# A change to a kernel

A Trainium2 kernel in raw Bass. Each change is traced through the code before it is run; then its result is given, and at the end why.

## The inputs

From the reference program:

~~~python
D_MODEL = 1024
BATCH = 1
SEQ = 256
DEPTH = 2
HEAD_DIM = 64
A_HEADS = 8
A_KV_HEADS = 2
A_WIDTH = A_HEADS * HEAD_DIM
A_KV_WIDTH = A_KV_HEADS * HEAD_DIM
IDX_HEADS = 4
IDX_DIM = 64
IDX_SCALE = (IDX_HEADS * IDX_DIM) ** -0.5
TOPK_MAX = 256
POOL_WINDOWS = (2, 4, 8, 16)
POOL_GROUP = 128
POOL_WIDTH = POOL_GROUP * len(POOL_WINDOWS)
EVEN_MIX_WIDTH = A_WIDTH + POOL_WIDTH
EVEN_IN_COLS = A_WIDTH + 2 * A_KV_WIDTH + IDX_HEADS * IDX_DIM + IDX_DIM + IDX_HEADS + POOL_WIDTH
C_HEADS = 16
C_WIDTH = C_HEADS * HEAD_DIM
D_FF = -(-8 * D_MODEL // (3 * 256)) * 256
N_EVEN = (DEPTH + 1) // 2
N_ODD = DEPTH // 2
Q_BLOCK = 128
EPS = 1e-6
DEPTH_2 = 1
RET_HEADS = 4
RET_DK = 128
RET_DV = 256
RET_CHUNK = 128
ROPE_BASE = 10000.0
MOBA_HEADS = 8
MOBA_DH = 64
MOBA_BLOCK = 256
MOBA_TOPK = 3
MOBA_QBLOCK = 64
FFN_HIDDEN = ((8 * D_MODEL + 3 * 256 - 1) // (3 * 256)) * 256
RET_QK = RET_HEADS * RET_DK
RET_V = RET_HEADS * RET_DV
MOBA_W = MOBA_HEADS * MOBA_DH
RMS_EPS = 1e-6
def setup_inputs(seed=0):
    out = dict(first_inputs(seed))
    for name, value in second_inputs(seed + 1).items():
        if name != "x":
            out[name + "_2"] = value
    return out
def setup_inputs(seed=0):
    import zlib
    import numpy as np
    out = dict(_drawn_inputs(seed))
    spreads = {}
    factors = {'ev_q_norm_g': 5.926,
     'ev_k_norm_g': 5.84,
     'norm1_w_2': 6.104,
     'q_norm_w_2': 8.0,
     'k_norm_w_2': 8.0,
     'norm2_w_2': 5.477}
    for name, (base, spread) in spreads.items():
        noise = np.random.default_rng([zlib.crc32(name.encode()), seed]).standard_normal(out[name].shape)
        drawn = base * np.exp(spread * noise) if base else spread * noise
        out[name] = __import__('jax').numpy.asarray(drawn.astype(out[name].dtype))
    for name, factor in factors.items():
        out[name] = (out[name] * factor).astype(out[name].dtype)
    return out
~~~

## The kernel

This version passes the check below. Parts that the changes do not touch are left out, as marked.

~~~python
from contextlib import ExitStack
import concourse.bass as bass
from concourse import mybir
import numpy as np
F32 = mybir.dt.float32
F32R = mybir.dt.float32r
ALU = mybir.AluOpType
ACT = mybir.ActivationFunctionType
AX_X = mybir.AxisListType.X
P = 128
SEQ = 256
NT = SEQ // P
D = 1024
KD = D // P
# ... lines 15 to 26 left out
RET_SCALE = 128 ** -0.5
# ... lines 28 to 35 left out
XT_BANKS = ((6, 7), (2, 3))
# ... lines 37 to 97 left out
def program(nc, x, norm_mix_g, norm_ffn_g, ev_w_in, ev_w_out, ev_q_norm_g, ev_k_norm_g, ev_pool_w,
# ... lines 99 to 125 left out
    U_QKV = [add_wide(od_w_qkv[0], 1024 * part + 512 * half)
             for part, half in ((0, 0), (1, 0), (0, 1), (1, 1), (2, 0), (2, 1))]
# ... lines 128 to 141 left out
    NORM_G = [norm_mix_g[0], norm_ffn_g[0], norm_mix_g[1], norm_ffn_g[1], norm1_w_2[0], None, norm2_w_2[0]]
    NORMS = [k for k in range(7) if NORM_G[k] is not None]
    FFN_NORM = (1, 3, 6)
    with ExitStack() as ctx:
        def sb(name, shape, dt=F32):
            return ctx.enter_context(nc.sbuf_tensor(name, shape, dt))
        def sem(name):
            return ctx.enter_context(nc.semaphore(name))
        raw = sb("raw", [P, RING, UNIT])
        high = sb("high", [P, RING, UNIT], F32R)
        low = sb("low", [P, RING, UNIT], F32R)
        xs = sb("xs", [P, NT, D])
        xn = sb("xn", [P, NT, D])
        xh = sb("xh", [P, KD, SEQ], F32R)
        xl = sb("xl", [P, KD, SEQ], F32R)
        mh = sb("mh", [P, KD, SEQ], F32R)
        ml = sb("ml", [P, KD, SEQ], F32R)
        gains = sb("gains", [P, D])
        gh = sb("gh", [P, 2, 2, SEQ], F32R)
        gl = sb("gl", [P, 2, 2, SEQ], F32R)
        arena = sb("arena", [P, 14 * 1024])
        DECAY_AT = CONST_COLS["decay"][0]
        cst = sb("cst", [P, DECAY_AT])
        identr = sb("identr", [P, P], F32R)
        selbias = sb("selbias", [P, TRI], F32R)
        poolw = sb("poolw", [P, 4, P])
        small = sb("small", [P, 256])
        psum = ctx.enter_context(nc.psum_tensor("psum", [P, 8, 512], F32))
# ... lines 170 to 172 left out
        ident = const("ident")
# ... lines 174 to 186 left out
        row_sum = small[:, 198:202].rearrange("p (b t) -> p b t", t=NT)
        row_inv = small[:, 202:206].rearrange("p (b t) -> p b t", t=NT)
        top8 = small[:, 206:214]
        idx_w = small[:, 214:222].rearrange("p (t h) -> p t h", t=NT)
        gn_mv = small[:, 222:238].rearrange("p (t h s) -> p t h s", t=NT, h=RET_HEADS)
# ... lines 192 to 200 stand in the diff
            return rstd[:, 2 * k + t:2 * k + t + 1]
        class Carve:
            def __init__(self, at=0):
                self.at = at
            def __call__(self, n):
                self.at += n
                assert self.at <= 14 * 1024, self.at
                return arena[:, self.at - n:self.at]
# ... lines 209 to 216 left out
        f_x = XT2.rearrange("p (k n) -> p k n", k=KD)
        f_C12, f_C22, f_C21, f_half = xn[:, 0, 0:512], xn[:, 0, 512:1024], xn[:, 1, 0:512], xn[:, 1, 512:512 + FC]
# ... lines 219 to 223 left out
        e_kw = take(SEQ)[0:KI_COLS, :]
        e_vqi = blocks(take(NT * 384), NT)
        e_kn = blocks(take(NT * SEQ), NT)
        e_qn = blocks(take(NT * 512), NT)
        e_kiT = take(SEQ)
        e_kT = blocks(take(2 * SEQ), 2)
        e_qiT = blocks(take(2 * SEQ), 2)
        e_qT = blocks(take(4 * SEQ), 4)
        e_u = blocks(take(NT * 512), NT)
        e_pm = blocks(take(4 * SEQ), 4)
        e_rel = take(NT * 4 * SEQ).rearrange("p (t h k) -> p t h k", t=NT, h=IDX_HEADS)
        e_score = take(SEQ)
        e_hit = take(SEQ)
# ... lines 237 to 239 left out
        o_qT = take(8 * SEQ).rearrange("p (f j t) -> p f j t", f=2, j=4)
        o_kT = take(8 * SEQ).rearrange("p (f j t) -> p f j t", f=2, j=4)
# ... lines 242 to 260 left out
        r_tok = xn[:, :, :].rearrange("p t (b n) -> p b t n", b=2)
        r_half = m_sq
        r_a = blocks(take(RET_HEADS * TRI), RET_HEADS)
        m_probsT = (probsT, r_a[:, 0:2, :])
        m_probs = (probs, r_a[:, 2:4, :])
        r_o = xn
        ident_in, masks_in, bands_in, rope_in = sem("ident_in"), sem("masks_in"), sem("bands_in"), sem("rope_in")
# ... lines 268 to 274 stand in the diff
        landed = [sem(f"landed{i}") for i in range(RING)]
        high_ready, low_ready, unit_used = sem("high_ready"), sem("low_ready"), sem("unit_used")
        masks_ready = sem("masks_ready")
        half_ready = sem("half_ready")
        q_gain_ready = sem("q_gain_ready")
        sumsq_ready, msq_ready, rstd_ready = sem("sumsq_ready"), sem("msq_ready"), sem("rstd_ready")
        xn_ready, xT_ready, xh_ready, xl_ready = sem("xn_ready"), sem("xT_ready"), sem("xh_ready"), sem("xl_ready")
        x_added = sem("x_added")
# ... lines 283 to 320 left out
        def bank(b, c0=0, c1=512):
            return psum[:, b, c0:c1]
        def t_bank(a, j):
            return M_LB[j % 2][0] if a else PT_BANK
        def pv_out(a, j, rows):
            return psum[rows, t_bank(a, j):t_bank(a, j) + NT, TRI:512]
        def probs_of(a, j):
            return m_probs[j % 2] if a else probs
# ... lines 329 to 336 stand in the diff
        wide_chunks = [(U_KVQI, 0, [(vqi_copied, 2), (head_normed, 2)]),
                       (U_POOL, 1, [(u_copied, 2)]), (U_Q, 0, [(head_normed, 4)])]
        wide_chunks += [(u, c % 2 if c < 3 else 0, [(qkv_copied, 2 * c + 2) if c < 4 else (v_copied, 2 * (c - 4) + 2)])
                        for c, u in enumerate(U_QKV)]
        P2_READS = [(head_normed, 6), (head_normed, 8), (mv_copied, 2), (roped, 2), (roped, 4), (rv_copied, 2),
# ... lines 342 to 400 left out
        def _(sp):
# ... lines 402 to 413 left out
            def up_quarter(f, dst, c, second, done):
                dst = dst.rearrange("p (k c) -> p k c", k=4)
                for j in range(2):
                    src = FFN_W[f][j][second * 4 * P:(second + 1) * 4 * P, c * FC:(c + 1) * FC]
                    sp.dma_start(dst[:, :, j * FC:(j + 1) * FC], src.rearrange("(k p) c -> p k c", p=P)).then_inc(done, 16)
            def load_up(f, c, second):
                r = ring_slot_free(U_FFN[f] + FFN_AT["U", c, second])
                up_quarter(f, raw[:, r, :], c, second, landed[r])
            def load_down(f, c):
                r = ring_slot_free(U_FFN[f] + FFN_AT["D", c])
                for j in range(2):
                    sp.dma_start(raw[:, r, j * D:(j + 1) * D], FFN_W[f][2][c * FC + j * P:c * FC + (j + 1) * P, :]
                                 ).then_inc(landed[r], 16)
            def load_ffn(f):
                n0 = U_FFN[f]
                p = FIRST_PAIR
                load_up(f, 0, 0)
                load_up(f, 0, 1)
                load_up(f, 1, 0)
# ... lines 433 to 445 stand in the diff
                        sp.wait_ge(low_ready, n0 + FFN_AT[unit] + 1)
                    load_up(f, p + 2, 0)
                    after_low("P", p, 5)
                    up_quarter(f, X11, p + 3, 0, x11_in)
                    load_up(f, p + 2, 1)
# ... lines 451 to 459 stand in the diff
                load_down(f, LAST_PAIR)
            ARENA_FREE = (U_EOUT + 5, U_FFN[1] + 1, U_WO + 3)
            for t, q in FIRST_ORDER:
                sp.dma_start(xs[:, t, q * 512:(q + 1) * 512], x[0, t * P:(t + 1) * P, q * 512:(q + 1) * 512]
                             ).then_inc(x_in[t][q], 16)
# ... lines 465 to 484 left out
            for t in range(NT):
                for h in range(2):
                    sp.wait_ge(x_added, 4 * 5 + 2 * t + h + 1)
                    sp.dma_start(out[0, t * P:(t + 1) * P, h * 512:(h + 1) * 512], xs[:, t, h * 512:(h + 1) * 512]).then_inc(stored, 16)
            sp.wait_ge(stored, 16 * 2 * NT)
# ... lines 490 to 499 stand in the diff
                for t in range(NT):
                    i = 2 * k + t
                    pool.wait_ge(sumsq_ready, 2 * e + t + 1)
                    nc.gpsimd.tensor_scalar(msq[:, i:i + 1], sumsq[:, i:i + 1], 1.0 / D, EPS,
                                            ALU.mult, ALU.add).then_inc(msq_ready, 1)
# ... lines 505 to 512 left out
            def load_small():
                with nc.allow_non_contiguous_dma(reason="gains of a head: one element per partition"):
# ... lines 515 to 520 left out
            def split_low(n):
                pool.wait_ge(high_ready, n + 1)
                pool.wait_ge(low_ready, n)
                nc.gpsimd.tensor_tensor(low[:, n % RING, :], raw[:, n % RING, :], high[:, n % RING, :].bitcast(F32), ALU.subtract
# ... lines 525 to 530 left out
            nc.gpsimd.tensor_scalar(q_gain, head_gain[:, 0:4:2], QK_SCALE, None, ALU.mult).then_inc(q_gain_ready, 1)
            nc.gpsimd.tensor_tensor(poolw[:], poolw[:], e_scale.rearrange("p (g d) -> p g d", g=4), ALU.mult).then_inc(poolw_scaled, 1)
# ... lines 533 to 544 left out
            for t in range(NT):
                pool.wait_ge(gn_var_ready, t + 1)
                nc.gpsimd.tensor_scalar(gn_var[:, t, :], gn_mv[:, t, :, 1], 1.0, GN_EPS,
                                        ALU.mult, ALU.add).then_inc(gn_step, 1)
# ... lines 549 to 553 left out
        def _(act):
            def split_high(n):
                if n >= N_UNITS:
                    return
                r = RING_AT[n] % RING
                cols = sum(s.shape[0] // P * c for _, c, s in units[n]) if units[n] else UNIT
                act.wait_ge(landed[r], landed_count(n))
                if n >= RING:
                    act.wait_ge(unit_used, n - RING + 1)
                nc.scalar.activation(high[:, n % RING, 0:cols], raw[:, r, 0:cols], ACT.Copy).then_inc(high_ready, 1)
            def block_high(n, src):
                act.wait_ge(unit_used, n - RING + 1)
                nc.scalar.activation(high[:, n % RING, :], src, ACT.Copy).then_inc(high_ready, 1)
            def split_high_halves(n):
# ... lines 568 to 571 left out
                nc.scalar.activation(high[:, r, 0:UNIT // 2], raw[:, r, 0:UNIT // 2], ACT.Copy).then_inc(first_half_high, 1)
                act.wait_ge(landed[r], 32 * (n // RING + 1) - 16)
                nc.scalar.activation(high[:, r, UNIT // 2:], raw[:, r, UNIT // 2:], ACT.Copy).then_inc(high_ready, 1)
            def x_high(k, e, dst=xh, amid={}):
                for t in range(NT):
                    for q in range(2):
                        if (t, q) in amid:
                            split_high(amid[t, q])
                        act.wait_ge(xT_ready, nth(k, t, q))
                        nc.scalar.activation(dst[:, 4 * q:4 * q + 4, t * P:(t + 1) * P],
                                             bank(XT_BANKS[t][q]).rearrange("p (k n) -> p k n", k=4), ACT.Copy
                                             ).then_inc(xh_ready, 1)
                        if e is not None and q != t:
                            row_squares(k, e, t)
            def row_squares(k, e, t):
                if e:
                    act.wait_ge(x_added, 4 * (e - 1) + 2 * t + 2)
                else:
                    for q in range(2):
                        act.wait_ge(x_in[t][q], 16)
                if 2 * e + t:
                    act.wait_ge(sumsq_ready, 2 * e + t)
                nc.scalar.activation(junk, xs[:, t, :], ACT.Square, accum_out=sumsq[:, 2 * k + t:2 * k + t + 1]
                                     ).then_inc(sumsq_ready, 1)
            def head_square(unit, t, e, n, k):
# ... lines 597 to 600 left out
                nc.scalar.activation(sq, bank(SETS[chunk_set(unit)][t], 0, n), ACT.Square,
                                     scale=x_rstd(k, t)).then_inc(head_sq, 1)
# ... lines 603 to 605 left out
            def headT_copy(event, dst, src, gain):
                act.wait_ge(headT_ready, event)
                nc.scalar.activation(dst, src, ACT.Copy, scale=gain).then_inc(headT_copied, 1)
            def copy_chunk(unit, t, dst, done, k, func=ACT.Copy):
                chunk_done(act, unit, t)
                scale = x_rstd(k, t)
                nc.scalar.activation(dst, bank(SETS[chunk_set(unit)][t]), func, scale=scale).then_inc(done, 1)
# ... lines 613 to 629 left out
            def softmax_out(a, j):
                act.wait_ge(pv_ready, 4 * a + j + 1)
                nc.scalar.activation(blocks(mh[:, j, :], NT), pv_out(a, j, slice(None)), ACT.Copy).then_inc(pv_high, 1)
# ... lines 633 to 638 left out
            def ffn(f):
                n0 = U_FFN[f]
                r0, r1 = x_rstd(FFN_NORM[f], 0), x_rstd(FFN_NORM[f], 1)
                def gated(c, t):
                    step_done(act, f, c, t)
                    if plain_seq(f, c):
                        act.wait_ge(hidden_ready, 2 * plain_seq(f, c) - 1 + t)
                    nc.scalar.activation(f_silu[:, t, :], bank(SETS[step_set(c)][t], 0, FC), ACT.Silu,
                                         scale=x_rstd(FFN_NORM[f], t)).then_inc(silu_ready, 1)
                def hiddenT(c):
# ... lines 649 to 652 left out
                    nc.scalar.activation(gh[:, s % 2], bank(6).rearrange("p (k n) -> p k n", k=2), ACT.Copy).then_inc(gh_ready, 1)
                def up(c, second):
                    split_high(n0 + FFN_AT["U", c, second])
                def down(c):
                    split_high(n0 + FFN_AT["D", c])
# ... lines 658 to 672 left out
                def silu_c11(p):
                    pair_product_done(p, 2)
                    nc.scalar.activation(f_half, bank(0, 0, FC), ACT.Silu, scale=r0).then_inc(pair_silu, 1)
# ... lines 676 to 678 left out
                def pair_begin(p):
# ... lines 680 to 684 left out
                    nc.scalar.activation(f_s1, bank(0), ACT.Copy, scale=r0).then_inc(s1_ready, 1)
# ... lines 686 to 691 left out
                    nc.scalar.activation(f_C22, bank(1), ACT.Copy).then_inc(s5_ready, 1)
# ... lines 693 to 699 left out
                def pair_end(p):
# ... lines 701 to 707 left out
                    gated(p + 2, 0)
                    silu_of(p, f_C22, c22_ready)
                    gated(p + 2, 1)
# ... lines 711 to 723 left out
                for t in range(NT):
                    for q in range(2):
                        act.wait_ge(xl_ready, nth(FFN_NORM[f], t, q))
                        nc.scalar.activation(f_x[:, 4 * q:4 * q + 4, t * P:(t + 1) * P],
                                             bank(XT_BANKS[t][q]).rearrange("p (k n) -> p k n", k=4), ACT.Copy).then_inc(x_copied, 1)
                up(1, 1)
                act.wait_ge(rstd_ready, 2 * NORMS.index(FFN_NORM[f]) + 2)
                gated(0, 0)
                gated(0, 1)
# ... lines 733 to 735 left out
                gated(1, 0)
                gated(1, 1)
                act.wait_ge(prep_step, 8 * f + 8)
                nc.scalar.activation(mh[:], f_x, ACT.Copy).then_inc(sums_high, 1)
# ... lines 740 to 743 left out
                gated(2, 0)
                gated(2, 1)
                pair_begin(FIRST_PAIR)
                pair_end(FIRST_PAIR)
                pair_begin(MIDDLE_PAIR)
                pair_end(MIDDLE_PAIR)
                pair_begin(LAST_PAIR)
# ... lines 751 to 764 stand in the diff
            split_high_halves(U_KVQI + 1)
            act.wait_ge(ident_in, 16)
            nc.scalar.activation(identr[:], ident, ACT.Copy).then_inc(masks_ready, 1)
            for t in range(NT):
                row_squares(0, 0, t)
            split_high(4)
            act.wait_ge(rstd_ready, 2)
            for t in range(NT):
                act.wait_ge(kw_ready, 1)
                kw = bank(KW_T_BANK, t * P, t * P + KI_COLS)
                nc.scalar.activation(e_kk[:, t, :].rearrange("p (r d) -> p r d", r=2),
                                     kw[:, 0:HD].unsqueeze(1).to_broadcast([P, 2, HD]), ACT.Copy, scale=x_rstd(0, t)
                                     ).then_inc(ki_copied, 1)
                nc.scalar.activation(idx_w[:, t, :], kw[:, HD:KI_COLS], ACT.Copy, scale=x_rstd(0, t)
                                     ).then_inc(idx_w_copied, 1)
            split_high(5)
            head_squares(U_KVQI, (0, 1), P, 0)
            for t in range(NT):
                nc.scalar.activation(e_vqi[:, t, :], bank(SET_A[t], P, 512), ACT.Copy, scale=x_rstd(0, t)).then_inc(vqi_copied, 1)
            split_high(6)
            for t in range(NT):
                act.wait_ge(idx_ready, t + 1)
                k = (t + 1) * P
                nc.scalar.activation(e_rel[:, t, :, 0:k].rearrange("p (j b) k -> p b j k", b=2),
                                     psum[:, 4 + 2 * t:6 + 2 * t, 0:2 * k].rearrange("p b (j k) -> p b j k", j=2),
                                     ACT.Relu, scale=IDX_SCALE).then_inc(rel_ready, 1)
            split_high(7)
            for t in range(NT):
                copy_chunk(U_POOL, t, e_u[:, t, :], u_copied, 0)
            split_high(8)
            act.wait_ge(pooled_ready, 1)
            nc.scalar.activation(e_pm.rearrange("p (b j) n -> p b (j n)", b=2), psum[:, 4:6, :], ACT.Copy).then_inc(pooled_copied, 1)
            act.wait_ge(small_in, 16 * 10)
            headT_copy(1, e_kT, blocks(bank(6), 2), head_gain[:, 1:2])
            split_high(9)
            head_square(U_Q, 0, 2, 512, 0)
            act.wait_ge(poolmix_ready, 1)
            nc.scalar.activation(mh[:, 4:8, :].rearrange("p (b j) n -> p b (j n)", b=2), psum[:, 6:8, :], ACT.Copy
                                 ).then_inc(poolmix_high, 1)
            head_square(U_Q, 1, 3, 512, 0)
            split_high(U_EOUT + 2)
# ... lines 806 to 810 left out
            split_high(U_EOUT + 3)
# ... lines 812 to 815 left out
            split_high(U_EOUT + 4)
            pair_T(0, 3)
            softmax_out(0, 3)
            split_high(U_EOUT + 5)
            x_high(1, 1)
            split_high(U_FFN[0] + 2)
            ffn(0)
            x_high(2, 2)
            split_high(U_QKV[0] + 2)
            act.wait_ge(rstd_ready, 6)
            def copy_T(half, f):
                for t in range(NT):
                    act.wait_ge(qkvT_ready, 4 * half + 2 * f + t + 1)
                    dst = (o_qT, o_kT)[f][:, half, :, t * P:(t + 1) * P]
                    nc.scalar.activation(dst, bank(QK_T_BANK[half, f] + t).rearrange("p (j n) -> p j n", j=4), ACT.Copy
                                         ).then_inc(qkvT_copied, 1)
            def stick_sigmoids(p):
                act.wait_ge(z_ready, p + 1)
                z = psum[:, z_bank(p):z_bank(p) + 2, 0:TRI]
# ... lines 835 to 838 left out
                nc.scalar.activation(o_stay, z, ACT.Sigmoid, scale=-QK_SCALE).then_inc(stay_ready, 1)
                if p:
                    act.wait_ge(a_ready, p)
                nc.scalar.activation(o_beta, z, ACT.Sigmoid, scale=QK_SCALE).then_inc(beta_ready, 1)
            def stick_aT(p):
# ... lines 844 to 846 left out
                nc.scalar.activation(o_aT[:, p % A_RING], psum[:, A_T_BANK:A_T_BANK + 2, 0:TRI], ACT.Copy).then_inc(aT_copied, 1)
            def stick_out(p):
                act.wait_ge(sbv_ready, p + 1)
                b = pv_bank(p)
                nc.scalar.activation(mh[:, p, :].rearrange("p (t n) -> p t n", t=NT), psum[:, b:b + 2, TRI:512], ACT.Copy
# ... lines 852 to 882 left out
            for j in range(2 * len(U_P2)):
# ... lines 884 to 888 left out
                if last:
# ... lines 890 to 901 left out
                    elif c >= 9:
                        g, half = divmod(c - 9, 2)
                        if half == 0 and g == 0:
                            act.wait_ge(logits_ready, 8)
                        if half == 0 and g == 1:
                            act.wait_ge(rscore_ready, RET_HEADS)
                        for t in range(NT):
                            copy_chunk(unit, t, (gate_a, gate_b)[g][:, t, half * 512:(half + 1) * 512], gates_ready, 4, ACT.Sigmoid)
                if j in MOBA_SOFT:
                    pair_exp(1, MOBA_SOFT[j], M_LB[MOBA_SOFT[j] % 2])
                split_high(U + j + 3)
# ... lines 913 to 920 left out
                if j in (16, 17):
                    for t in range(NT):
                        act.wait_ge(ropeT_ready, 2 * (j - 16) + t + 1)
                        nc.scalar.activation((r_qT, r_kT)[j - 16][:, :, t * P:(t + 1) * P],
                                             bank((4, 6)[j - 16] + t).rearrange("p (j n) -> p j n", j=4), ACT.Copy,
                                             scale=(1.0, RET_SCALE)[j - 16]).then_inc(ropeT_copied, 1)
            for t in range(NT):
                for q in range(2):
                    act.wait_ge(retT_ready, 2 * t + q + 1)
                    nc.scalar.activation(xh[:, 4 * q:4 * q + 4, t * P:(t + 1) * P],
                                         bank(2 + 2 * t + q).rearrange("p (k n) -> p k n", k=4), ACT.Copy).then_inc(ret_high, 1)
            split_high(U_MOBA + 3)
            split_high(U_MOBA + 4)
            for n in range(U_RET, U_WO - 1):
                split_high(n + 3)
            x_high(5, None, mh)
            for n in range(U_WO, U_FFN[2]):
                split_high(n + 2)
            x_high(6, 5)
            split_high(U_FFN[2] + 2)
            ffn(2)
        @block.vector
        def _(dve):
            def split_low(n):
# ... lines 945 to 948 left out
                nc.vector.tensor_tensor(low[:, n % RING, 0:cols], raw[:, RING_AT[n] % RING, 0:cols],
                                        high[:, n % RING, 0:cols].bitcast(F32), ALU.subtract).then_inc(low_ready, 1)
            def block_low(n, src):
                dve.wait_ge(high_ready, n + 1)
                nc.vector.tensor_tensor(low[:, n % RING, :], src, high[:, n % RING, :].bitcast(F32), ALU.subtract
                                        ).then_inc(low_ready, 1)
            def split_low_halves(n):
                i, r = HALVED.index(n), n % RING
                dve.wait_ge(first_half_high, i + 1)
                nc.vector.tensor_tensor(low[:, r, 0:UNIT // 2], raw[:, r, 0:UNIT // 2], high[:, r, 0:UNIT // 2].bitcast(F32),
                                        ALU.subtract).then_inc(first_half_low, 1)
                dve.wait_ge(high_ready, n + 1)
                nc.vector.tensor_tensor(low[:, r, UNIT // 2:], raw[:, r, UNIT // 2:], high[:, r, UNIT // 2:].bitcast(F32),
                                        ALU.subtract).then_inc(low_ready, 1)
            def half(h):
                return slice(h * 512, (h + 1) * 512)
            def x_low(k, t, q, hi=xh, lo=xl):
                dve.wait_ge(xh_ready, nth(k, t, q))
                s = (slice(None), slice(4 * q, 4 * q + 4), slice(t * P, (t + 1) * P))
                nc.vector.tensor_tensor(lo[s], bank(XT_BANKS[t][q]).rearrange("p (k n) -> p k n", k=4),
                                        hi[s].bitcast(F32), ALU.subtract).then_inc(xl_ready, 1)
            def x_parts(k, add, scale, hi=xh, lo=xl, amid={}):
                for h in range(2):
                    add(0, h)
                    scale(0, h)
                add(1, 0)
                scale(1, 0)
                x_low(k, 0, 0, hi, lo)
                add(1, 1)
                scale(1, 1)
                for t, q in ((0, 1), (1, 0), (1, 1)):
                    if (t, q) in amid:
                        split_low(amid[t, q])
                    x_low(k, t, q, hi, lo)
# ... lines 983 to 987 left out
            def residual(unit, end, banks):
                def add(t, h):
                    tall_done(unit, end, t, h)
                    nc.vector.tensor_tensor(xs[:, t, half(h)], bank(banks[2 * t + h]), xs[:, t, half(h)], ALU.add
                                            ).then_inc(x_added, 1)
# ... lines 993 to 1006 stand in the diff
                    dve.wait_ge(head_sq, e + 1)
                    sq = (e_sq if e < 4 else m_sq)[:, e % 2, 0:heads * HD]
                    nc.vector.tensor_reduce(head_ss[:, e, 0:heads], sq.rearrange("p (h d) -> p h d", h=heads),
                                            AX_X, ALU.add).then_inc(head_sum, 1)
                    dve.wait_ge(head_sum, e + 1)
                    nc.vector.tensor_scalar(head_ms[:, e, 0:heads], head_ss[:, e, 0:heads], 1.0 / HD, EPS,
                                            ALU.mult, ALU.add).then_inc(head_ms_ready, 1)
            def head_scale(e, src, dst, heads, k):
                dve.wait_ge(head_rs_ready, e + 1)
                return nc.vector.scalar_tensor_tensor(out=dst, in0=src, scalar=x_rstd(k, e % 2), in1=heads, op0=ALU.mult, op1=ALU.mult)
# ... lines 1017 to 1032 left out
            def softmax_norm(a, h):
# ... lines 1034 to 1037 left out
                for t, (c0, c1) in enumerate(((0, P), (P, TRI))):
                    p = probs_of(a, h // 2)[:, b, c0:c1]
                    nc.vector.tensor_scalar(p, p, row_inv[:, b, t:t + 1], None, ALU.mult).then_inc(probs_ready, 1)
            def softmax_out(a, j):
                dve.wait_ge(pv_high, 4 * a + j + 1)
                nc.vector.tensor_tensor(blocks(ml[:, j, :], NT), pv_out(a, j, slice(None)), blocks(mh[:, j, :].bitcast(F32), NT),
                                        ALU.subtract).then_inc(pv_low, 1)
# ... lines 1045 to 1050 left out
            def ffn(f):
                n0 = U_FFN[f]
                r0, r1 = x_rstd(FFN_NORM[f], 0), x_rstd(FFN_NORM[f], 1)
                def gated(c, t):
                    dve.wait_ge(silu_ready, 2 * plain_seq(f, c) + t + 1)
                    if c:
                        dve.wait_ge(hiddenT_ready, down_seq(f, PLAIN[PLAIN.index(c) - 1]) + 1)
                    nc.vector.scalar_tensor_tensor(out=f_hidden[:, t, :], in0=bank(SETS[step_set(c)][t], FC, 2 * FC),
                                                   scalar=x_rstd(FFN_NORM[f], t), in1=f_silu[:, t, :],
                                                   op0=ALU.mult, op1=ALU.mult).then_inc(hidden_ready, 1)
                def hiddenT(c):
                    b = DOWN_SEQ[c] % 2
                    dve.wait_ge(gh_ready, down_seq(f, c) + 1)
                    nc.vector.tensor_tensor(gl[:, b], bank(6).rearrange("p (k n) -> p k n", k=2), gh[:, b].bitcast(F32),
                                            ALU.subtract).then_inc(gl_ready, 1)
                def up(c, second):
                    split_low(n0 + FFN_AT["U", c, second])
                def down(c):
                    split_low(n0 + FFN_AT["D", c])
                def low_of(p, i):
                    src = {1: X11, 2: X21, 3: X22, 4: XT2, 5: XT1, 6: XT2, 7: XT1}[i]
                    block_low(n0 + FFN_AT["P", p, i], src)
# ... lines 1073 to 1076 left out
                def t1(p):
# ... lines 1078 to 1081 left out
                    nc.vector.tensor_tensor(XT1, X12, X11, ALU.subtract).then_inc(t_ready, 1)
                def t2(p):
# ... lines 1084 to 1089 left out
                    nc.vector.tensor_tensor(XT2, X22, XT1, ALU.subtract).then_inc(t_ready, 1)
                def t4(p):
                    dve.wait_ge(x21_in, 32 * pair_seq(f, p) + 32)
                    low_done(p, 6)
                    nc.vector.tensor_tensor(XT2, X21, XT2, ALU.subtract).then_inc(t_ready, 1)
                def t3(p):
                    dve.wait_ge(t_ready, 4 * pair_seq(f, p) + 2)
                    low_done(p, 5)
                    nc.vector.tensor_tensor(XT1, X22, X12, ALU.subtract).then_inc(t_ready, 1)
                def x_sums():
# ... lines 1100 to 1102 left out
                    nc.vector.tensor_tensor(f_x, f_x, bank(7, 0, SEQ).unsqueeze(1).to_broadcast([P, KD, SEQ]), ALU.mult
# ... lines 1104 to 1107 left out
                    nc.vector.tensor_tensor(a21, a11, a21, ALU.subtract).then_inc(prep_step, 1)
                    dve.wait_ge(prep_step, at + 5)
                    nc.vector.tensor_tensor(a11, a22, a11, ALU.subtract).then_inc(prep_step, 1)
                    dve.wait_ge(prep_step, at + 7)
                    nc.vector.tensor_tensor(a12, a12, a11, ALU.subtract).then_inc(prep_step, 1)
# ... lines 1113 to 1126 left out
                def c21(p):
                    pair_product_done(p, 4)
                    nc.vector.scalar_tensor_tensor(out=f_C21, in0=bank(7), scalar=r1, in1=f_C21, op0=ALU.mult, op1=ALU.add
                                                   ).then_inc(c21_ready, 1)
                def gate_c11(p):
                    dve.wait_ge(pair_silu, 4 * pair_seq(f, p) + 1)
                    nc.vector.scalar_tensor_tensor(out=f_half, in0=bank(0, FC, 2 * FC), scalar=r0, in1=f_half,
                                                   op0=ALU.mult, op1=ALU.mult).then_inc(pair_hidden, 1)
                def gate_of(p, c, nth_silu):
                    dve.wait_ge(pair_silu, 4 * pair_seq(f, p) + nth_silu)
                    nc.vector.tensor_tensor(c[:, 0:FC], c[:, FC:], c[:, 0:FC], ALU.mult).then_inc(pair_hidden, 1)
                def pair_begin(p):
# ... lines 1139 to 1141 left out
                    low_of(p, 5)
# ... lines 1143 to 1149 left out
                    low_of(p, 6)
                    if p == LAST_PAIR:
                        t3(p)
                        low_of(p, 2)
                        t4(p)
                        hiddenT(w[2])
                    else:
                        t4(p)
# ... lines 1158 to 1165 stand in the diff
                        low_of(p, 3)
                        up(p + 2, 0)
                        gate_c11(p)
                    else:
                        low_of(p, 3)
# ... lines 1171 to 1174 left out
                    low_of(p, 7)
# ... lines 1176 to 1178 left out
                    low_of(p, 4)
                    u3_and_c22(p)
                    low_of(p + 3, 1)
                    gate_of(p, f_C22, 3)
                    gated(p + 2, 0)
                    gated(p + 2, 1)
                    down(p + 1)
                def last_pair_end(p):
                    low_of(p, 3)
                    u2(p)
                    low_of(p, 7)
# ... lines 1190 to 1193 left out
                    low_of(p, 4)
# ... lines 1195 to 1204 left out
                for t in range(NT):
                    nc.vector.tensor_scalar(f_diag[:, t, :], ident, x_rstd(FFN_NORM[f], t), None, ALU.mult).then_inc(prep_step, 1)
                up(1, 1)
                gated(0, 0)
                gated(0, 1)
# ... lines 1210 to 1213 left out
                gated(1, 0)
                gated(1, 1)
                dve.wait_ge(sums_high, f + 1)
                nc.vector.tensor_tensor(ml[:], f_x, mh[:].bitcast(F32), ALU.subtract).then_inc(sums_low, 1)
                up(2, 1)
# ... lines 1219 to 1226 stand in the diff
                pair_begin(MIDDLE_PAIR)
                pair_end(MIDDLE_PAIR)
                pair_begin(LAST_PAIR)
# ... lines 1230 to 1245 stand in the diff
            split_low(5)
            head_sums((0, 1), 2)
            dve.wait_ge(rstd_ready, 2)
            dve.wait_ge(kiT_ready, 1)
            nc.vector.tensor_copy(e_kiT, bank(4, 0, SEQ)).then_inc(kiT_copied, 1)
# ... lines 1251 to 1271 left out
            def topk_scores(t):
                cols, mask, score = topk(t)
                dve.wait_ge(rel_ready, t + 1)
                for h in range(IDX_HEADS):
                    step(nc.vector.scalar_tensor_tensor(out=score, in0=e_rel[:, t, h, 0:(t + 1) * P], scalar=idx_w[:, t, h:h + 1],
                                                        in1=score if h else mask, op0=ALU.mult, op1=ALU.add))
# ... lines 1278 to 1282 left out
            def topk_mask(t):
                cols, mask, score = topk(t)
                hit = e_hit[:, 0:(t + 1) * P]
                step(nc.vector.tensor_scalar(hit, score, TAKEN, -MASKED, ALU.is_equal, ALU.mult))
# ... lines 1287 to 1300 left out
            nc.vector.tensor_tensor(ml[:, 4:8, :].rearrange("p (b j) n -> p b (j n)", b=2), psum[:, 6:8, :],
                                    mh[:, 4:8, :].bitcast(F32).rearrange("p (b j) n -> p b (j n)", b=2), ALU.subtract
# ... lines 1303 to 1321 left out
            x_parts(1, residual(U_EOUT, U_FFN[0], TALL_MID), gained(1, 1), amid={(1, 1): U_EOUT + 5})
            split_low(U_FFN[0] + 2)
            add = ffn(0)
            x_parts(2, add, gained(2, 2), amid={(1, 1): U_QKV[0] + 1})
            split_low(U_QKV[0] + 2)
            def stick_weights(p):
# ... lines 1328 to 1332 left out
                for e in range(2):
                    for c0, c1 in ((0, P), (P, TRI)):
                        stay = o_stay[:, e, c0 + 1:c1][:, ::-1]
                        nc.vector.tensor_tensor_scan(o_later[:, e, c0:c1 - 1][:, ::-1], stay, hold[:, c0 + 1:c1][:, ::-1], 1.0,
                                                     ALU.mult, ALU.max).then_inc(later_ready, 1)
# ... lines 1338 to 1341 left out
                nc.vector.tensor_tensor(o_a, o_beta, o_later, ALU.mult).then_inc(a_step, 1)
                dve.wait_ge(a_step, p + 1)
                diagonals = o_a.rearrange("p e (b n) -> p e b n", n=P)[:, :, 0:TRI // P:2, :]
                nc.vector.tensor_tensor(diagonals, diagonals, keep.unsqueeze(1).unsqueeze(1).to_broadcast([P, 2, 2, P]),
                                        ALU.mult).then_inc(a_ready, 1)
# ... lines 1347 to 1368 left out
            for j in range(2 * len(U_P2)):
# ... lines 1370 to 1376 left out
                if last and c in (3, 4):
# ... lines 1378 to 1380 left out
                    for t in range(NT):
# ... lines 1382 to 1388 left out
                        for x in range(2):
                            nc.vector.scalar_tensor_tensor(out=dst[:, :, x, :], in0=src[:, :, x, :], scalar=x_rstd(4, t), in1=spread(0, x),
                                                           op0=ALU.mult, op1=ALU.mult).then_inc(rope_step, 1)
                            nc.vector.scalar_tensor_tensor(out=tmp[:, :, x, :], in0=src[:, :, 1 - x, :], scalar=x_rstd(4, t), in1=spread(1, x),
                                                           op0=ALU.mult, op1=ALU.mult).then_inc(rope_step, 1)
# ... lines 1394 to 1405 left out
                if j == 18:
                    dve.wait_ge(decay_in, 16)
                    for h in range(RET_HEADS):
                        dve.wait_ge(rscore_ready, h + 1)
                        nc.vector.tensor_tensor(r_a[:, h, :], bank(4 + h, 0, TRI), decay[:, h, :], ALU.mult).then_inc(decayed, 1)
# ... lines 1411 to 1419 left out
                if j == 22:
                    dve.wait_ge(rg_ready, 4)
                    for t in range(NT):
# ... lines 1423 to 1429 left out
                        nc.vector.tensor_tensor(r_o[:, t, :], r_o[:, t, :], r_gate[:, t, :], ALU.mult).then_inc(ret_ready, 1)
            for t in range(NT):
                for q in range(2):
                    dve.wait_ge(ret_high, 2 * t + q + 1)
                    s = (slice(None), slice(4 * q, 4 * q + 4), slice(t * P, (t + 1) * P))
                    nc.vector.tensor_tensor(xl[s], bank(2 + 2 * t + q).rearrange("p (k n) -> p k n", k=4),
                                            xh[s].bitcast(F32), ALU.subtract).then_inc(ret_low, 1)
# ... lines 1437 to 1450 left out
            def mix(t, h):
# ... lines 1452 to 1454 left out
                nc.vector.tensor_tensor(xn[:, t, half(h)], gate_a[:, t, half(h)], gate_b[:, t, half(h)], ALU.add
                                        ).then_inc(xn_ready, 1)
# ... lines 1457 to 1466 left out
        def _(pe):
# ... lines 1468 to 1472 left out
            def wait_x(k, t, q):
                pe.wait_ge(xl_ready, nth(k, t, q))
            def wide_unit(n, second, banks, cols, done, xk=None, mid=None, free=(), bank_free=None):
# ... lines 1476 to 1480 left out
                for t in range(NT):
# ... lines 1482 to 1485 left out
                    if xk is not None:
                        wait_x(xk, t, second)
                    for k in range(4):
                        kk = 4 * second + k
# ... lines 1490 to 1529 left out
            def xT(k, parts):
                for t, q in parts:
                    pe.wait_ge(xn_ready, nth(k, t, q))
                    transposes(XT_BANKS[t][q], [xn[:, t, (4 * q + j) * P:(4 * q + j + 1) * P] for j in range(4)], xT_ready)
# ... lines 1534 to 1560 left out
            def ffn(f, xk, late=None):
# ... lines 1562 to 1583 left out
                def x_tile(t, q):
                    def tile(k):
                        s = (slice(None), 4 * q + k, slice(t * P, (t + 1) * P))
                        return xh[s], xl[s]
# ... lines 1588 to 1644 left out
                xT(xk, XT_BEFORE)
                wide_unit(n0, 0, SET_C, 512, wide_ready[2], xk=xk, mid=lambda: xT(xk, XT_MID))
# ... lines 1647 to 1654 left out
                hiddenT(1)
                wide_unit(n0 + FFN_AT["U", 2, 1], 1, SET_A, 512, wide_ready[0])
                pair_begin(FIRST_PAIR)
                pair_end(FIRST_PAIR)
                pair_begin(MIDDLE_PAIR)
# ... lines 1660 to 1681 stand in the diff
                ins.then_inc(unit_used, 1)
            def index_kw():
                pe.wait_ge(kw_copied, 1)
                for t in range(NT):
                    ins = nc.tensor.transpose(bank(KW_T_BANK, t * P, t * P + KI_COLS), e_kw[:, t * P:(t + 1) * P],
                                              ident[0:KI_COLS, 0:KI_COLS])
# ... lines 1688 to 1709 left out
            def pooling():
# ... lines 1711 to 1713 left out
                for g in range(4):
                    dst = bank(4 + g // 2, (g % 2) * SEQ, (g % 2 + 1) * SEQ)
                    c = slice(g * P, (g + 1) * P)
                    nc.tensor.matmul(dst, e_u[:, 0, c], bands[:, g, 0:SEQ], start=True, stop=False, skip_group_check=True)
                    ins = nc.tensor.matmul(dst[:, P:SEQ], e_u[:, 1, c], bands[:, g, SEQ:TRI], start=False, stop=True,
                                           skip_group_check=True)
                ins.then_inc(pooled_ready, 1)
            def pool_mix():
# ... lines 1722 to 1724 left out
                for g in range(4):
                    ins = nc.tensor.matmul(bank(6 + g // 2, (g % 2) * SEQ, (g % 2 + 1) * SEQ), poolw[:, g, :], e_pm[:, g, :],
# ... lines 1727 to 1790 left out
            def qk_T(half, f):
                for t in range(NT):
                    pe.wait_ge(qkv_copied, 4 * half + 2 * f + t + 1)
                    transposes(QK_T_BANK[half, f] + t, [o_tok[:, f, t, j * P:(j + 1) * P] for j in range(4)], qkvT_ready)
            def stick_z(p):
                half, j = divmod(p, 4)
# ... lines 1797 to 1830 left out
            def stick_pv(p, u):
                half, j = divmod(p, 4)
# ... lines 1833 to 1837 left out
                pe.wait_ge(v_copied, 2 * half + 2)
# ... lines 1839 to 1878 left out
            for j in range(2 * len(U_P2)):
                c, second = divmod(j, 2)
# ... lines 1881 to 1958 left out
~~~

## The check

Each version is built for the chip and then run in the instruction-level simulator with its race detector on. The run must end, and the outputs must be finite and agree with the reference within bounds. A version can fail by a data race, a semaphore race, a deadlock, NaN or inf, wrong values, a read of memory that it has not written, or a refusal by the build. The simulator fills memory that was never written with NaN and refuses most reads of bytes that still belong to an earlier tile.

## Change 1, to the kernel above

~~~diff
--- before.py
+++ after.py
@@ -192,9 +192,10 @@
         gn_rstd = small[:, 238:246].rearrange("p (t h) -> p t h", t=NT)
         gn_var = small[:, 246:254].rearrange("p (t h) -> p t h", t=NT)
         head_rs = sb("head_rs", [P, 8, 8])
+        first_gain = sb("first_gain", [P, KD])
         gn_stats = sb("gn_stats", [P, NT, RET_HEADS, 6])
-        ones = arena[:, 0:P]
-        FIRST_GAIN_BANKS = (0, 1)
+        FIRST_GAIN_BANK = 0
+        FIRST_XT_BANKS = ((6, 7), (2, 3))
         junk = arena[:, 13 * 1024:14 * 1024]
         TALLS = {u: i + 1 for i, u in enumerate((U_EOUT, U_FFN[0], U_OOUT, U_FFN[1], U_MOBA, U_RET, U_WO, U_FFN[2]))}
         def x_rstd(k, t):
@@ -268,7 +269,8 @@
         decay_in = sem("decay_in")
         x_in = [[sem(f"x_in{t}_{q}") for q in range(2)] for t in range(NT)]
         first_gain_in, gains_in = sem("first_gain_in"), sem("gains_in")
-        ones_ready, zeros_ready, first_gain_ready = sem("ones_ready"), sem("zeros_ready"), sem("first_gain_ready")
+        first_gain_T, first_gain_ready = sem("first_gain_T"), sem("first_gain_ready")
+        first_xT, first_high, first_low = sem("first_xT"), sem("first_high"), sem("first_low")
         first_half_in = [sem(f"first_half_in{i}") for i in range(2)]
         first_half_high, first_half_low = sem("first_half_high"), sem("first_half_low")
         small_in = sem("small_in")
@@ -329,8 +331,11 @@
         def probsT_of(a, j):
             return m_probsT[j % 2] if a else probsT
         def nth(k, t, q):
-            return 4 * k + (t + 2 * q if k == 0 else 2 * t + q) + 1
+            return 4 * (k - 1) + 2 * t + q + 1
         FIRST_ORDER = ((0, 0), (1, 0), (0, 1), (1, 1))
+        def first_xT_out(kk):
+            j = kk % 4
+            return psum[:, FIRST_XT_BANKS[kk // 4][j // 2], j % 2 * SEQ:(j % 2 + 1) * SEQ]
         HALVED = (U_KVQI, U_KVQI + 1)
         def slot_tile(ring, n, k, cols):
             return ring[:, n % RING, k * cols:(k + 1) * cols]
@@ -433,13 +438,13 @@
                 load_up(f, 1, 1)
                 sp.wait_ge(low_ready, ARENA_FREE[f])
                 load_down(f, 0)
+                load_up(f, 2, 0)
                 up_quarter(f, X11, p, 0, x11_in)
+                load_up(f, 2, 1)
                 up_quarter(f, X12, p + 1, 0, x12_in)
-                load_up(f, 2, 0)
+                load_down(f, 1)
                 up_quarter(f, X22, p + 1, 1, x22_in)
                 up_quarter(f, X21, p, 1, x21_in)
-                load_up(f, 2, 1)
-                load_down(f, 1)
                 load_down(f, 2)
                 for p in PAIRS[:-1]:
                     def after_low(*unit):
@@ -451,9 +456,9 @@
                     load_down(f, p + 1)
                     after_low("P", p, 2)
                     up_quarter(f, X21, p + 3, 1, x21_in)
+                    after_low("P", p, 3)
                     up_quarter(f, X12, p + 4, 0, x12_in)
                     load_down(f, p + 2)
-                    after_low("P", p, 3)
                     up_quarter(f, X22, p + 4, 1, x22_in)
                     load_down(f, p)
                 load_down(f, LAST_PAIR + 1)
@@ -490,10 +495,12 @@
         @block.gpsimd
         def _(pool):
             def load_gain(k, m):
-                pool.wait_ge(xn_ready, 4 * k_before[m])
+                if m == 1:
+                    pool.wait_ge(first_gain_T, 1)
+                else:
+                    pool.wait_ge(xn_ready, 4 * (k_before[m] - 1))
                 pool.dma_start(gains[:], NORM_G[k].partition_broadcast(P)).then_inc(gains_in, 16)
             k_before = {m: NORMS[m - 1] + 1 for m in range(1, len(NORMS))}
-            nc.gpsimd.memset(ones, 1.0).then_inc(ones_ready, 1)
             nc.gpsimd.memset(neg_half, -0.5).then_inc(half_ready, 1)
             pool.wait_ge(half_ready, 1)
             def row_rstd(k, e):
@@ -751,14 +758,24 @@
                 last_pair_end(LAST_PAIR)
                 split_high(n0 + FFN_UNITS)
                 split_high(n0 + FFN_UNITS + 1)
-            act.dma_start(gains[P - 1:P, :], NORM_G[0].rearrange("(o n) -> o n", o=1)).then_inc(first_gain_in, 16)
             act.dma_start(ident, consts[:, 0:P]).then_inc(ident_in, 16)
-            for t, q in FIRST_ORDER:
-                if q:
-                    split_high(t)
-                act.wait_ge(xT_ready, nth(0, t, q))
-                nc.scalar.activation(xh[:, 4 * q:4 * q + 4, t * P:(t + 1) * P],
-                                     bank(XT_BANKS[t][q]).rearrange("p (k n) -> p k n", k=4), ACT.Copy).then_inc(xh_ready, 1)
+            act.dma_start(gains[0:KD, 0:P], NORM_G[0].rearrange("(k p) -> k p", k=KD)).then_inc(first_gain_in, 16)
+            def first_x_high(kk):
+                if kk % 2 == 0:
+                    act.wait_ge(first_xT, kk // 2 + 1)
+                nc.scalar.activation(xh[:, kk, :], first_xT_out(kk), ACT.Copy, scale=first_gain[:, kk:kk + 1]
+                                     ).then_inc(first_high, 1)
+            act.wait_ge(first_gain_ready, 1)
+            first_x_high(0)
+            first_x_high(1)
+            split_high(0)
+            first_x_high(2)
+            first_x_high(3)
+            first_x_high(4)
+            first_x_high(5)
+            split_high(1)
+            first_x_high(6)
+            first_x_high(7)
             split_high_halves(U_KVQI)
             act.wait_ge(unit_used, U_KI + 2)
             nc.scalar.activation(e_kw, psum[0:KI_COLS, KW_BANK, 0:SEQ], ACT.Copy).then_inc(kw_copied, 1)
@@ -993,14 +1010,9 @@
                 return add
             def gained(k, e):
                 def scale(t, h):
-                    if e:
-                        dve.wait_ge(x_added, 4 * (e - 1) + 2 * t + h + 1)
-                        dve.wait_ge(gains_in, 16 * e)
-                    else:
-                        dve.wait_ge(x_in[t][h], 16)
-                        dve.wait_ge(first_gain_ready, h + 1)
-                    gain = gains[:, half(h)] if e else bank(FIRST_GAIN_BANKS[h])
-                    nc.vector.tensor_tensor(xn[:, t, half(h)], xs[:, t, half(h)], gain, ALU.mult).then_inc(xn_ready, 1)
+                    dve.wait_ge(x_added, 4 * (e - 1) + 2 * t + h + 1)
+                    dve.wait_ge(gains_in, 16 * e)
+                    nc.vector.tensor_tensor(xn[:, t, half(h)], xs[:, t, half(h)], gains[:, half(h)], ALU.mult).then_inc(xn_ready, 1)
                 return scale
             def head_sums(events, heads):
                 for e in events:
@@ -1158,8 +1170,8 @@
                         if p == MIDDLE_PAIR:
                             down(w[2])
                             hiddenT(w[2])
+                        low_of(p, 2)
                         t3(p)
-                        low_of(p, 2)
                 def pair_end(p):
                     if p > FIRST_PAIR:
                         u2(p)
@@ -1219,8 +1231,8 @@
                 t1(FIRST_PAIR)
                 low_of(FIRST_PAIR, 1)
                 hiddenT(1)
+                gated(2, 0)
                 down(1)
-                gated(2, 0)
                 gated(2, 1)
                 pair_begin(FIRST_PAIR)
                 pair_end(FIRST_PAIR)
@@ -1230,16 +1242,24 @@
                 last_pair_end(LAST_PAIR)
                 split_low(n0 + FFN_UNITS)
                 return residual(n0, n0 + FFN_UNITS, TALL_MID)
-            nc.vector.memset(gains[0:P - 1, :], 0.0).then_inc(zeros_ready, 1)
-            first_gained = gained(0, 0)
-            for t, q in FIRST_ORDER:
-                first_gained(t, q)
-            x_low(0, 0, 0)
-            x_low(0, 1, 0)
+            def first_x_low(kk):
+                dve.wait_ge(first_high, kk + 1)
+                nc.vector.scalar_tensor_tensor(out=xl[:, kk, :], in0=first_xT_out(kk), scalar=first_gain[:, kk:kk + 1],
+                                               in1=xh[:, kk, :].bitcast(F32), op0=ALU.mult, op1=ALU.subtract
+                                               ).then_inc(first_low, 1)
+            dve.wait_ge(first_gain_T, 1)
+            nc.vector.tensor_copy(first_gain[:], bank(FIRST_GAIN_BANK, 0, KD)).then_inc(first_gain_ready, 1)
+            dve.wait_ge(first_gain_ready, 1)
+            first_x_low(0)
+            first_x_low(1)
             split_low(0)
-            x_low(0, 0, 1)
+            first_x_low(2)
+            first_x_low(3)
+            first_x_low(4)
+            first_x_low(5)
             split_low(1)
-            x_low(0, 1, 1)
+            first_x_low(6)
+            first_x_low(7)
             split_low_halves(U_KVQI)
             split_low_halves(U_KVQI + 1)
             split_low(4)
@@ -1660,22 +1680,26 @@
                 pair_end(MIDDLE_PAIR)
                 pair_begin(LAST_PAIR)
                 last_pair_end(LAST_PAIR)
+            def first_x_T(t, q):
+                pe.wait_ge(x_in[t][q], 16)
+                for j in range(4):
+                    kk = 4 * q + j
+                    ins = nc.tensor.transpose(first_xT_out(kk)[:, t * P:(t + 1) * P], xs[:, t, kk * P:(kk + 1) * P], ident)
+                    if t and j % 2:
+                        ins.then_inc(first_xT, 1)
+            pe.wait_ge(ident_in, 16)
             pe.wait_ge(first_gain_in, 16)
-            pe.wait_ge(ones_ready, 1)
-            pe.wait_ge(zeros_ready, 1)
-            for q in range(2):
-                nc.tensor.matmul(bank(FIRST_GAIN_BANKS[q]), ones, gains[:, q * 512:(q + 1) * 512], start=True, stop=True
-                                 ).then_inc(first_gain_ready, 1)
-            pe.wait_ge(ident_in, 16)
-            xT(0, FIRST_ORDER)
+            nc.tensor.transpose(bank(FIRST_GAIN_BANK, 0, KD), gains[0:KD, 0:P], ident[0:KD, 0:KD]).then_inc(first_gain_T, 1)
+            for t, q in FIRST_ORDER:
+                first_x_T(t, q)
             def index_unit(second):
                 n = U_KI + second
                 pe.wait_ge(low_ready, n + 1)
-                wait_x(0, 1, second)
                 dst = psum[0:KI_COLS, KW_BANK, 0:SEQ]
                 for k in range(4):
                     kk = 4 * second + k
                     wh, wl = slot_tile(high, n, k, KI_COLS), slot_tile(low, n, k, KI_COLS)
+                    pe.wait_ge(first_low, kk + 1)
                     nc.tensor.matmul(dst, wh, xh[:, kk, :], start=kk == 0, stop=False, skip_group_check=True)
                     nc.tensor.matmul(dst, wl, xh[:, kk, :], start=False, stop=False, skip_group_check=True)
                     ins = nc.tensor.matmul(dst, wh, xl[:, kk, :], start=False, stop=kk == KD - 1, skip_group_check=True)
~~~

### Trace

1. Inventory, in diff order.
- `first_gain` [P,8] is added. `ones` and `FIRST_GAIN_BANKS` go. `FIRST_GAIN_BANK = 0` and `FIRST_XT_BANKS` (6,7),(2,3) appear.
- Semaphores: `ones_ready` and `zeros_ready` go; `first_gain_T`, `first_xT`, `first_high` and `first_low` come.
- `nth` is rebased to `4*(k-1)`; `first_xT_out` is added.
- SP: the FFN loads are reordered, and `after_low("P", p, 3)` moves ahead of the X12 load.
- Pool: `load_gain` waits change and the memset of `ones` is dropped.
- ACT: the gain DMA becomes [8,128]; `first_x_high` is added.
- DVE: the `e == 0` case of `gained` goes. `low_of(p, 2)` precedes `t3`, and `gated(2, 0)` precedes `down(1)`. `first_x_low` replaces the first norm's scaling.
- PE: transposes of `xs` are direct, and `index_unit` waits per kk.

2. Gain layout. The DMA puts g[128k+p] at `gains[k, p]`, k in 0..7. PE waits `ident_in` and `first_gain_in`, then transposes with `ident[0:KD, 0:KD]` into bank 0, columns 0..7, giving [128,8]. DVE waits `first_gain_T` 1, copies to `first_gain`, increments `first_gain_ready`, and waits for that itself before using it as a pointer scalar. The Vector page warns that a statistic used at once as a scalar is read stale; this wait covers it. ACT has `act.wait_ge(first_gain_ready, 1)`. The old zero fill of rows 0..126 has no reader left, since only rows 0..7 and columns 0..127 are read.

3. Is the raw transpose the same algebra? Column kk of xT at partition p is x[:, 128kk+p], and the factor is `first_gain[p, kk]` = g[128kk+p]. Scaling after the transpose therefore gives the same product. The low part is x*g minus `xh`, using `op0=mult, op1=subtract`. Its operands are one PSUM tensor, one SBUF tensor and an SBUF scalar, which is within the limit of one PSUM tensor input. ACT Copy with a pointer scale is an ordinary ACTIVATE scale.

4. Counts of `first_xT`. The order is (0,0),(1,0),(0,1),(1,1). At (1,0), j=1 gives 1 and j=3 gives 2; at (1,1) they give 3 and 4. Value 1 means kk 0 and 1 hold both t halves of bank 6. ACT waits 1, 2, 3, 4 at kk 0, 2, 4, 6. For kk=4 the output is bank 2, written at (0,1) and (1,1), so value 3 is right. For kk=7 it is bank 3, columns 256..511, value 4. The increment is on the transpose itself and matmuls complete in order. PE never writes a bank that ACT has been allowed to read.

5. ACT against DVE on one bank. After `first_high` 1, DVE reads bank 6 columns 0..255 while ACT may read columns 256..511 for kk=1. Nothing orders these two reads. The PSUM page says reads against reads on one bank and quadrant also collide on silicon. Does the check catch a read pair? The old first stage had ACT finish each bank before DVE took it, so that stage gives no cover. In the printed code, ACT copies `bank(SET_A[t], P, 512)` into `e_vqi`, and the chunk table releases that bank on two separate events, `(vqi_copied, 2), (head_normed, 2)`. That suggests ACT and DVE readers share a bank there too, though the lines that could order them are left out. There are no conflicting bytes. This stays a real risk, not settled by a printed line.

6. PE against readers. `index_unit` writes `KW_BANK`, whose value is left out. Formerly its first half started after lows (0,0) and (1,0), banks 6 and 2, with 7 and 3 perhaps still in use. Now it starts after `first_low` 1, with 6, 7, 2 and 3 all in use. It conflicts only if `KW_BANK` is 6 or 2, or 7 or 3. Bank 0 is safe: the DVE copy precedes `first_low` 1. Later units follow the kk=7 wait, `first_low` 8, so every first-stage bank read and every `xh`/`xl` write is done. Any leftover `nth(0, ...)` wait would be at most 0.

7. Do the first stages lock? PE needs `low_ready` 1. DVE `split_low(0)` follows `first_x_low(1)` and needs `high_ready` 1, which ACT gives after kk=1. `split_low(1)` follows kk=5 on both engines. ACT waits on no DVE event beyond the gain copy. No cycle.

8. The rebased counts. `xn_ready`, `xT_ready`, `xh_ready` and `xl_ready` have lost their four k=0 increments. nth(1,0,0) = 1 and nth(6,1,1) = 24, with six norm stages k=1..6 of four each (mix supplies k=5). `NORMS` is [0,1,2,3,4,6]. `load_gain` for m=2 waits 4*(2-1)=4, after k=1's scaling; m=5 waits 4*(5-1)=16, after k=4. For m=1 it waits `first_gain_T`, meaning PE has read `gains`, and that read followed `first_gain_in`. The overwrite is ordered. DVE waits `gains_in` 16*e as before.

9. SP prologue: now D0, U20, X11, U21, X12, D1, X22, X21, D2. Ring loads keep their relative order U20, U21, D1, D2, so the slot counts hold. Could a ring wait need X12? `t1(FIRST_PAIR)` is the first reader of X12, and DVE has already done `up(2, 1)` by then. D1's slot belongs to a unit at least `RING` ring loads earlier, before U21, hence before `t1`. X22 and X21 sit behind only that. `RING` is left out, but any value of 3 or 4 closes this. Arena writes still follow the `ARENA_FREE` wait.

10. X12 reuse. DVE now runs t4, `low_of(p, 2)`, t3, then `low_of(p, 3)`. t3 reads X22 and X12. The X12 load for p+4 now sits after `after_low("P", p, 3)`, a low issued after t3 on the in-order DVE. X21 is read by t4 and low 2, and its reload follows low 2. X22's reload follows low 3. `t_ready` still runs t1, t2, t4, t3, and t3's own waits are unchanged.

11. `load_down(p + 2)` now waits for low 3. For the first pair nothing between low 2 and low 3 is a down split. For the middle pair `down(w[2])` comes before low 2, and `up(p + 2, 0)` follows low 3 with its load issued earlier. No cycle in the printed lines.

12. `gated(2, 0)` before `down(1)`: it waits for `silu_ready`, which needs PE's U(2,1), whose low came from `up(2, 1)`, and for `hiddenT_ready` of chunk 1. PE issues `hiddenT(1)` and then that unit before `pair_begin`, so neither requires low D1. ACT lines 740 to 743 are left out, but ACT's own order is unchanged.

13. Space grows by 32 bytes a partition and semaphores by two; neither total can be formed from the print.

14. Weighing: counts, layout and reorderings close. The riskiest new access is DVE reading half of bank 6 beside ACT reading the other half. The bytes are ordered by `dve.wait_ge(first_high, kk + 1)`, but the bank is not. If that is flagged it would be a bank conflict. The hidden `KW_BANK` comes next. The forecast is a pass.

Verdict before the run: it passes the check (chance of passing: 77 in 100).

### Result

The version failed with a data race.

~~~text
PsumBankConflict: PSUM bank conflict (core 0): DVE READ(psum) and the earlier Activation READ(psum) both use PSUM bank 6, partitions 0-31, and nothing orders them: the earlier instruction is Activation instruction #4 and engine DVE is only synchronized with Activation instructions through #3.
Prior Instruction I-654 : ACT Activation out=[dt.float32r@xh_set+256:[[2048, 128], [1, 256]]] in=[dt.float32@psum_set+3328:[[4096, 128], [1, 256]], 0, dt.float32@first_gain_set+1:[[8, 128], [1, 1]], 0] func=ActivationFunctionType.Copy  update:S[first_high]++1
Current Instruction I-1994 : DVE TensorScalarPtr wait:S[first_high]>=1 out=[dt.float32r@xl_set:[[2048, 128], [1, 256]]] in=[dt.float32@psum_set+3072:[[4096, 128], [1, 256]], dt.float32@first_gain_set:[[8, 128], [1, 1]], dt.float32@xh_set:[[2048, 128], [1, 256]]] op0=AluOpType.mult reverse0=False op1=AluOpType.subtract reverse1=False apply_transpose=False is_tensor_scalar_addr=False is_scalar_tensor_tensor=True is_tensor_tensor_scan=False negate_second_output=False  update:S[first_low]++1
~~~

## Trying a fix

Step 5 found this unordered read pair. Offset 3072, bank 6, is DVE's kk=0; 3328 is ACT's kk=1, instruction #4. DVE's `first_high` wait reaches only #3. Each low must wait for both highs of its bank: 2, 4, 6, 8. The other pairs share the slip.

~~~diff
--- before.py
+++ after.py
@@ -1244,5 +1244,5 @@
                 return residual(n0, n0 + FFN_UNITS, TALL_MID)
             def first_x_low(kk):
-                dve.wait_ge(first_high, kk + 1)
+                dve.wait_ge(first_high, 2 * (kk // 2) + 2)
                 nc.vector.scalar_tensor_tensor(out=xl[:, kk, :], in0=first_xT_out(kk), scalar=first_gain[:, kk:kk + 1],
                                                in1=xh[:, kk, :].bitcast(F32), op0=ALU.mult, op1=ALU.subtract
~~~

Banks 6, 7, 2 and 3 each hold one pair of kk, and ACT never returns to a bank within this stage, so the even counts order every DVE read after both ACT reads. ACT waits for no `first_low`, and `split_high(0)` and `split_high(1)` follow whole pairs, so no cycle arises. The hidden `KW_BANK` and the left-out FFN lines, where this first fault may mask another, are the remaining risk; a pass is likely. Chance of passing: 85 in 100.

The patched version passed the check.

The run confirms that waiting for both highs of a bank orders the reads, and it reports no fault at `KW_BANK` or in the left-out FFN lines; the patched version was not run on a chip. The patch cures the fault. It gives up the overlap of each even kk's low with ACT's next copy. A wait on `first_low` before each odd kk in `first_x_high` would be another place to mend.

## Why change 1 failed

The deciding rule is in the Trainium skill's page on PSUM: two engines on one bank and quadrant at once collide, reads against reads and disjoint columns included. A chip would be harmed if the two reads overlap in time: `PSUM_COLLISION`, status 1004, and mostly wrong data for the readers.

Before the change, one ACT copy took a whole bank of four column tiles, and `x_low` waited for that copy, so ACT had no further read of the bank left in that stage.

The trace in hindsight. Step 5 found the exact pair and the page's rule, then left it as "a real risk, not settled by a printed line". The printed lines did settle that the pair is unordered: `first_x_high(0)` and `first_x_high(1)` follow each other with no wait on `first_low`, and DVE waited only for the first. The step instead leaned on "There are no conflicting bytes" and on the `e_vqi` copy, whose ordering it admitted was unseen. Step 14 then forecast a pass over it.

Step 6 is wrong that `index_unit` starts after `first_low` 1 with 6, 7, 2 and 3 all in use. Its first wait is `pe.wait_ge(low_ready, n + 1)`, and `split_low(0)` stands after `first_x_low(1)` on DVE. By then both engines have finished with bank 6, and only 7, 2 and 3 can still be in use. The patched version passed with that part unchanged.

To carry over. When a change splits a PSUM bank into pieces that one engine reads and signals one at a time for a second engine, check whether the first engine's next read falls in the same bank and quadrant. If it does, a wait must order it against the second engine's access. Disjoint columns and read-only access do not excuse it.
